# A change to a kernel

A Trainium2 kernel in raw Bass. Each change is traced through the code before it is run; then its result is given, and at the end why.

## The inputs

From the reference program:

~~~python
D_MODEL = 2048
BATCH = 1
SEQ = 256
DEPTH = 1
DEC_BATCH = 8
DEC_SEQ = 1
PAST_LEN = 2048
PAGE_SIZE = 128
D_MIX = D_MODEL
D_HGRN = D_MIX // 2
HGRN_DK = 128
HGRN_DV = 128
HGRN_HEADS = D_HGRN // HGRN_DV
D_FORGET = HGRN_HEADS * HGRN_DK
D_POOL = D_MIX - D_HGRN
POOL_WINDOWS = (2, 4, 8, 16)
N_POOL = len(POOL_WINDOWS)
D_PG = D_POOL // N_POOL
POOL_BUF = max(POOL_WINDOWS) - 1
D_IN = 2 * D_FORGET + 2 * D_HGRN + D_POOL
D_FF = -(-(8 * D_MODEL) // (3 * 256)) * 256
PLE_DIM = 256
CHUNK = 16
EPS = 1e-6
kernel_name = "hymba_hgrn2_multiscale_pool_decoder"
_drawn_inputs = setup_inputs
def setup_inputs(seed: int = 0) -> dict:
    key = jax.random.key(seed)
    ks = jax.random.split(key, 20)
    f32 = jnp.float32
    def nrm(k, shape, scale):
        return jax.random.normal(k, shape, f32) * scale
    def gain(k, shape):
        return 1.0 + 0.02 * jax.random.normal(k, shape, f32)
    return {
        'x_prompt': nrm(ks[0], (BATCH, SEQ, D_MODEL), 1.0),
        'x_sample': nrm(ks[1], (DEC_BATCH, DEC_SEQ, D_MODEL), 1.0),
        'state_hgrn': nrm(ks[2], (DEPTH, DEC_BATCH, HGRN_HEADS, HGRN_DK, HGRN_DV), 0.5),
        'state_pool': nrm(ks[3], (DEPTH, DEC_BATCH, POOL_BUF, D_POOL), 1.0),
        'p_prompt': nrm(ks[4], (DEPTH, BATCH, SEQ, PLE_DIM), 1.0),
        'p_sample': nrm(ks[5], (DEPTH, DEC_BATCH, DEC_SEQ, PLE_DIM), 1.0),
        'g_mix': gain(ks[6], (DEPTH, D_MODEL)),
        'w_in': nrm(ks[7], (DEPTH, D_MODEL, D_IN), D_MODEL ** -0.5),
        'lb_logits': nrm(ks[8], (DEPTH, D_FORGET), 0.5),
        'g_head': gain(ks[9], (DEPTH, HGRN_DV)),
        'w_pool': nrm(ks[10], (DEPTH, N_POOL, D_PG, D_PG), D_PG ** -0.5),
        'pool_scale': gain(ks[11], (DEPTH, D_POOL)),
        'w_out': nrm(ks[12], (DEPTH, D_MIX, D_MODEL), D_MIX ** -0.5),
        'g_ffn': gain(ks[13], (DEPTH, D_MODEL)),
        'w_gate_up': nrm(ks[14], (DEPTH, D_MODEL, 2 * D_FF), D_MODEL ** -0.5),
        'w_down': nrm(ks[15], (DEPTH, D_FF, D_MODEL), D_FF ** -0.5),
        'w_ple': nrm(ks[16], (DEPTH, PLE_DIM, D_MODEL), PLE_DIM ** -0.5),
        'g_ple': gain(ks[17], (DEPTH, D_MODEL)),
        'w_ple_gate': nrm(ks[18], (DEPTH, D_MODEL, D_MODEL), D_MODEL ** -0.5),
        'g_final': gain(ks[19], (D_MODEL,)),
    }
def setup_inputs(seed=0):
    import zlib
    import numpy as np
    out = dict(_drawn_inputs(seed))
    spreads = {}
    factors = {'g_head': 7.106, 'pool_scale': 5.444, 'g_ffn': 4.746, 'g_ple': 7.438, 'g_final': 2.91}
    for name, (base, spread) in spreads.items():
        noise = np.random.default_rng([zlib.crc32(name.encode()), seed]).standard_normal(out[name].shape)
        drawn = base * np.exp(spread * noise) if base else spread * noise
        out[name] = __import__('jax').numpy.asarray(drawn.astype(out[name].dtype))
    for name, factor in factors.items():
        out[name] = (out[name] * factor).astype(out[name].dtype)
    return out
~~~

## The kernel

This version passes the check below. Parts that the changes do not touch are left out, as marked.

~~~python
from contextlib import ExitStack
import numpy as np
import concourse.bass as bass
from concourse import mybir
ALU = mybir.AluOpType
ACT = mybir.ActivationFunctionType
F32 = mybir.dt.float32
F16 = mybir.dt.float16
U8 = mybir.dt.uint8
P = 128
D = 2048
KT = D // P
SEQ = 256
NSAMP = 8
TOK = SEQ + NSAMP
HEADS = 8
DK = 128
PAIRS = HEADS // 2
# ... lines 19 to 24 left out
EPS = 1e-6
LEVELS = 8
# ... lines 27 to 32 left out
WSCALE = 1024.0
NSCALE = 8.0
HSCALE = 0.25
C_N = 1.0 / (WSCALE * NSCALE)
C_FFN = C_N
# ... lines 38 to 43 stand in the diff
for _name, _n in VEC_ROWS:
    VEC_AT[_name] = (sum(n for _, n in VEC_ROWS[:len(VEC_AT)]), _n)
NVEC = sum(n for _, n in VEC_ROWS)
class Stage:
    def __init__(self, prev, groups, bpg, closed=False, vstep=None, after_pad=False, dmas=1):
# ... lines 49 to 93 left out
SIG_FFN = 6 * TPG
SIG_GATE = SIG_FFN + 2 * S_FFN.groups
IN_COLS = (0, 2, 4, 1, 3, 5, 8, 9, 6, 7)
IN_KIND = ("q", "f", "v", "q", "f", "v", "u", "u", "g", "g")
IN_HALF = (0, 0, 0, 1, 1, 1, 0, 1, 0, 1)
# ... lines 99 to 106 stand in the diff
for _b in range(IN_BLOCKS):
    for _c in range(QUADS):
        _r = _b - QUAD_AT[_c]
        if _r == 0:
            JOBS += [(f"dg_{_c}_{a}", "dve") for a in range(2)]
        elif _r in range(2, 16, 2):
            JOBS += [(f"lv_{_c}_{_r // 2 - 1}", "dve")]
        elif _r in (9, 11):
            JOBS += [(f"vt_{2 * _c + (_r - 9) // 2}", "act")]
        elif _r == 16:
            JOBS += [(f"cr_{_c}", "act")]
        elif _r in (18, 19):
            JOBS += [(f"ks_{2 * _c + _r - 18}", "act")]
        elif _r in (20, 21):
            JOBS += [(f"o_{2 * _c + _r - 20}", "act")]
        elif _r == 22:
            JOBS += [(f"sf_{_c}", "act")]
    for _p in range(PAIRS):
# ... lines 125 to 133 stand in the diff
    if _b in U_LAST_AT:
        JOBS += [(f"ut_{U_LAST_AT.index(_b)}", "act")]
    if _b == OSS_AT:
        JOBS += [("oss", "dve")]
    if _b in O_NORM_AT:
        JOBS += [(f"ot_{O_NORM_AT.index(_b)}", "dve")]
JOBS += [(f"xt_{k}", "act") for k in range(KT // 2)]
JOBS += [(f"ot_{j}", "dve") for j in range(2, PAIRS)]
JOBS += [(f"xt_{k}", "act") for k in range(KT // 2, KT)]
# ... lines 143 to 146 left out
JOB = {name: n for n, (name, _) in enumerate(JOBS)}
JOB_BANKS = 4
MASKS = P + (LEVELS - 1) * (P // 2)
def job_value(name):
    return JOB[name] + 1
def drained_value(n):
    return sum(e == JOBS[n][1] for _, e in JOBS[:n + 1])
def drain_of(name):
    return JOBS[JOB[name]][1], drained_value(JOB[name])
def build(nc, io):
    with ExitStack() as ctx:
        def sb(name, shape, dt=F32):
            return ctx.enter_context(nc.sbuf_tensor(name, shape, dt))
        def sem(name):
            return ctx.enter_context(nc.semaphore(name))
# ... lines 162 to 165 left out
        mix = sb("mix", [P, KT * TOK])
        xe = sb("xe", [P, 3 * D])
        big = sb("big", [P, 6 * HEADS * TOK])
        hid = sb("hid", [P, KT * TOK])
# ... lines 170 to 179 left out
        q_all, f_all, k_all, v_all, sg_all, u_all = (part(n) for n in range(6))
# ... lines 181 to 187 left out
        ple_smp = big[0:NSAMP, 3 * D + 2 * PLE:3 * D + 3 * PLE]
# ... lines 189 to 191 left out
        e_sq, e_ssq = mix[:, 0:TOK], mix[:, TOK:2 * TOK]
        y_tok = big[:, 0:2 * D].rearrange("p (a d) -> p a d", a=2)
        y_smp = big[0:NSAMP, 2 * D:3 * D]
        pd_hi = big[:, 0:HEADS * TOK // 2].bitcast(F16).rearrange("p (k t) -> p k t", t=TOK)
        pd_lo = big[:, HEADS * TOK // 2:HEADS * TOK].bitcast(F16).rearrange("p (k t) -> p k t", t=TOK)
# ... lines 197 to 204 stand in the diff
        u_last = hid[0:POOL_BUF + NSAMP, 3136:4160]
# ... lines 206 to 211 stand in the diff
        a32 = sb("a32", [P, 2, TOK])
        tg32 = sb("tg32", [P, 2, TOK])
        ident = sb("ident", [P, P])
        ones = sb("ones", [P, P])
        ident16 = sb("ident16", [P, P], F16)
        masks = sb("masks", [P, MASKS], U8)
        rcnt = sb("rcnt", [P, 4, 16])
        win_sel = sb("win_sel", [NSAMP * POOL_BUF, 4, NSAMP])
# ... lines 220 to 228 left out
        rt = sb("rt", [P, HEADS * 2])
        ss_o = sb("ss_o", [P, HEADS, 2])
        rs_o = sb("rs_o", [P, HEADS, 2])
        o_smp = sb("o_smp", [P, HEADS, NSAMP])
        o_sq = sb("o_sq", [P, HEADS, NSAMP])
        o_ms = sb("o_ms", [P, HEADS, NSAMP])
# ... lines 235 to 240 left out
        wrk = ctx.enter_context(nc.psum_tensor("wrk", [P, JOB_BANKS, 512], F32))
        landed = [sem(f"landed{s}") for s in range(RAW_SLOTS)]
        hi_done, lo_done, used = sem("hi_done"), sem("lo_done"), sem("used")
        acc_done, acc_free = sem("acc_done"), sem("acc_free")
        gate_ready = sem("gate_ready")
        job_done = sem("job_done")
        drained = {"act": sem("drained_act"), "dve": sem("drained_dve")}
        x_in = [sem("x_in0"), sem("x_in1"), sem("x_in_smp")]
        id_in, c_in, v_in, p_in, buf_in = sem("id_in"), sem("c_in"), sem("v_in"), sem("p_in"), sem("buf_in")
        state_in = [sem("state_in0"), sem("state_in1")]
        state_out = [sem("state_out0"), sem("state_out1")]
        stored, buf_stored = sem("stored"), sem("buf_stored")
# ... lines 253 to 258 stand in the diff
        mix_tmp, mix_hi, mix_ready = sem("mix_tmp"), sem("mix_hi"), sem("mix_ready")
        chain = sem("chain")
        esum_ready, hsq_ready, diag_ready = sem("esum_ready"), sem("hsq_ready"), sem("diag_ready")
        out_chain, ffn_chain, down_chain, gate_chain = (sem(n) for n in ("out_chain", "ffn_chain", "down_chain", "gate_chain"))
        e_rstd, e_ready, osq_ready, kv4_ready, xn_bc, rs_final = sem("e_rstd"), sem("e_ready"), sem("osq_ready"), sem("kv4_ready"), sem("xn_bc"), sem("rs_final")
        y_scaled = sem("y_scaled")
        rs0_ready, xn_act = sem("rs0_ready"), sem("xn_act")
        ff_ready, hg_ready, xn_o = sem("ff_ready"), sem("hg_ready"), sem("xn_o")
# ... lines 267 to 269 left out
        def y_out(eng, k, scaled):
            name = f"yt_{k}"
            eng.wait_ge(job_done, job_value(name))
# ... lines 273 to 275 left out
            scaled(y_smp[:, cols], ps[0:NSAMP, SEQ:SEQ + P], rs[0:NSAMP, 2:3] if k >= Y_EARLY else 1.0).then_inc(drained[JOBS[JOB[name]][1]], 1)
# ... lines 277 to 279 left out
        def rows(ap):
# ... lines 281 to 286 left out
        def _(sp):
# ... lines 288 to 309 left out
            sp.dma_start(x_tok[:, 1, :], io["x_prompt"][0, P:SEQ, :]).then_inc(x_in[1], 16)
# ... lines 311 to 331 left out
            for c in range(2):
                if c == 0:
                    sp.wait_ge(y_scaled, 3)
                else:
                    sp.wait_ge(drained["dve"], drain_of(f"yt_{KT - 2}")[1])
                    sp.wait_ge(drained["act"], drain_of(f"yt_{KT - 1}")[1])
# ... lines 338 to 344 left out
            sp.wait_ge(state_out[0], 16 * PAIRS)
            sp.wait_ge(state_out[1], 16 * PAIRS)
        @block.gpsimd
        def _(pool):
# ... lines 349 to 370 left out
                last = nc.gpsimd.memset(win[n][:, :, 0:WPAD], 0.0)
            last.then_inc(zero_ready, 1)
            for p in range(PAIRS):
                for h in (2 * p, 2 * p + 1):
                    pool.wait_ge(drained["dve"], drain_of(f"ou_{p}_3")[1])
# ... lines 376 to 383 stand in the diff
                    pool.wait_ge(job_done, job_value("sb"))
                    nc.gpsimd.memset(kv_wide[1], 0.0).then_inc(zero_ready, 1)
            pool.wait_ge(drained["act"], drain_of("ut_1")[1])
            pool.dma_start(io["new_pool_prompt"][0, 0, :, :], u_last[0:POOL_BUF, :]).then_inc(buf_stored, 16)
            pool.dma_start(io["new_pool_sample"][0, :, POOL_BUF - 1, :], u_last[POOL_BUF:, :]).then_inc(buf_stored, 16)
        @block.scalar
        def _(act):
# ... lines 391 to 415 left out
            def wait_job(name):
                act.wait_ge(job_done, job_value(name))
# ... lines 418 to 426 left out
            act.wait_ge(mean_ready, 1)
            nc.scalar.activation(rs[:], rs[:], ACT.Sqrt).then_inc(rstd_ready, 1)
            act.wait_ge(rs0_ready, 1)
            nc.scalar.activation(xn_tok[:, 1, :], x_tok[:, 1, :], ACT.Copy, scale=rs[:, 1:2]).then_inc(xn_act, 1)
# ... lines 431 to 438 left out
            nc.scalar.activation(lbt[:, 1, :], lbt[:, 0, :], ACT.Exp).then_inc(rstd_ready, 1)
# ... lines 440 to 448 left out
            def quad_part(c, r):
                if r in (9, 11):
                    name = f"vt_{2 * c + (r - 9) // 2}"
                    wait_job(name)
                    nc.scalar.activation(v_tok[:, r - 9:r - 7], wrk[:, JOB[name] % JOB_BANKS, :]
                                         .rearrange("p (h a v) -> p h a v", h=2, a=2), ACT.Copy).then_inc(drained["act"], 1)
                elif r == 16:
                    wait_job(f"cr_{c}")
                    nc.scalar.activation(scores[:, 2], wrk[:, JOB[f"cr_{c}"] % JOB_BANKS, :]
                                         .rearrange("p (h t) -> p h t", h=4), ACT.Copy).then_inc(drained["act"], 1)
                elif r in (18, 19):
                    name = f"ks_{2 * c + r - 18}"
                    wait_job(name)
                    nc.scalar.activation(k_end_tok[:, 2 * r - 36:2 * r - 34], wrk[:, JOB[name] % JOB_BANKS, :]
                                         .rearrange("p (h a v) -> p h a v", h=2, a=2), ACT.Copy).then_inc(drained["act"], 1)
                elif r in (20, 21):
                    p = 2 * c + r - 20
                    wait_job(f"o_{p}")
                    if p:
                        act.wait_ge(drained["act"], drain_of(f"o_{p - 1}")[1])
# ... lines 469 to 473 left out
                    nc.scalar.activation(o_tok[:, 2 * p:2 * p + 2], o_ps, ACT.Copy).then_inc(drained["act"], 1)
                elif r == 22:
# ... lines 476 to 478 left out
                    nc.scalar.activation(s_final[:], wrk[:, JOB[f"sf_{c}"] % JOB_BANKS, :]
                                         .rearrange("p (h v) -> p h v", h=4), ACT.Copy).then_inc(drained["act"], 1)
                    act.wait_ge(drained["act"], drain_of(f"sf_{c}")[1])
                    act.dma_start(io["new_hgrn_prompt"][0, 0, 4 * c:4 * c + 4].rearrange("h d v -> d h v"), s_final[:])\
                        .then_inc(sf_out, 16)
# ... lines 484 to 494 stand in the diff
                    .then_inc(drained["act"], 1)
            def mix_high(j):
                act.wait_ge(mix_tmp, j + 1)
                nc.scalar.activation(m_hi[:, 2 * j:2 * j + 2, 0:SEQ], (a32, tg32)[j % 2][:, :, 0:SEQ], ACT.Copy)\
                    .then_inc(mix_hi, 1)
            for b in range(IN_BLOCKS):
# ... lines 501 to 508 left out
                for p in range(PAIRS):
                    sample_part(p, b - SAMPLE_AT[p])
                if b in U_LAST_AT:
                    n = U_LAST_AT.index(b)
                    wait_job(f"ut_{n}")
                    nc.scalar.activation(u_last[:, n * 512:(n + 1) * 512],
                                         wrk[0:POOL_BUF + NSAMP, JOB[f"ut_{n}"] % JOB_BANKS, :], ACT.Copy)\
                        .then_inc(drained["act"], 1)
# ... lines 517 to 528 stand in the diff
                for b in (2 * j, 2 * j + 1):
                    split(S_OUT, 0, b)
                for n in range(TPG):
                    wait_tile(act, S_POOL, 0, n, j)
# ... lines 533 to 538 stand in the diff
            for j in range(2, PAIRS):
                mix_high(j)
            for k in range(KT // 2, KT):
                x_tile(k)
            def square_h(i):
# ... lines 544 to 552 left out
            for j in range(4):
# ... lines 554 to 558 left out
                if j == 0:
                    act.wait_ge(mean_ready, 4)
                    nc.scalar.activation(rs[:], rs[:], ACT.Sqrt).then_inc(rstd_ready, 1)
                for k in ((), range(0, 2), range(2, 6), range(6, KT))[j]:
                    act.wait_ge(xn_ready, 2 + k + 1)
                    nc.scalar.activation(n_hi[:, k, :], ntmp(k), ACT.Copy).then_inc(n_hi_ready, 1)
# ... lines 565 to 567 left out
            act.wait_ge(mean_ready, 5)
            nc.scalar.activation(rstd_bc, rstd_bc, ACT.Sqrt).then_inc(rstd_ready, 1)
# ... lines 570 to 584 left out
            act.wait_ge(mean_ready, 6)
            nc.scalar.activation(rs[:], rs[:], ACT.Sqrt).then_inc(rstd_ready, 1)
            act.wait_ge(rs_final, 1)
            act.wait_ge(drained["dve"], drain_of(f"yt_{Y_EARLY - 2}")[1])
            act.wait_ge(drained["act"], drain_of(f"yt_{Y_EARLY - 1}")[1])
# ... lines 590 to 593 left out
        def _(dve):
            links = [0]
            stt, ts, tt = nc.vector.scalar_tensor_tensor, nc.vector.tensor_scalar, nc.vector.tensor_tensor
            def link(ins):
                if isinstance(ins, str):
                    dve.wait_ge(drained["dve"], drain_of(ins)[1])
                    return
                links[0] += 1
                ins.then_inc(chain, 1)
                dve.wait_ge(chain, links[0])
            def split(st, i, j):
                dve.wait_ge(hi_done, st.block(i, j) + 1)
                stt(lo[:, st.hl_slot(j), :], raw[:, st.raw_slot(j), :], WSCALE, hi[:, st.hl_slot(j), :],
                    ALU.mult, ALU.subtract).then_inc(lo_done, 1)
# ... lines 608 to 616 left out
            def wait_job(name):
                dve.wait_ge(job_done, job_value(name))
            def newton(r, v, tmp):
                link(stt(tmp, r, -0.5, r, ALU.mult, ALU.mult))
                link(tt(tmp, tmp, v, ALU.mult))
                return stt(r, tmp, 1.5, r, ALU.add, ALU.mult)
# ... lines 623 to 633 left out
            def drain(ins, name):
                ins.then_inc(drained["dve"], 1)
                return name
            def bank(name):
                return wrk[:, JOB[name] % JOB_BANKS, :]
# ... lines 639 to 644 left out
            newton(rs[:], ss[:], rt[:, 0:3]).then_inc(rs0_ready, 1)
# ... lines 646 to 648 left out
            ts(xn_smp, x_smp, rs[0:NSAMP, 2:3], None, ALU.mult).then_inc(xn_ready, 1)
            ts(xn_tok[:, 0, :], x_tok[:, 0, :], rs[:, 0:1], None, ALU.mult).then_inc(xn_ready, 1)
            wait_job("vec")
            drain(nc.vector.tensor_copy(vec[:], bank("vec")[:, 0:NVEC]), "vec")
            dve.wait_ge(drained["dve"], 1)
# ... lines 654 to 660 left out
            tt(lbt[:, 0, :], v("lb_logits"), v("lb_logits"), ALU.subtract).then_inc(const_ready, 1)
            dve.wait_ge(const_ready, 2)
            split(S_IN, 0, 0)
            for k in range(KT):
# ... lines 665 to 667 left out
                drain(stt(n_lo[:, k, :], bank(f"n1_{k}")[:, 0:TOK], gm8[:, k:k + 1], n_hi[:, k, :],
                          ALU.mult, ALU.subtract), f"n1_{k}")
            dve.wait_ge(rstd_ready, 2)
# ... lines 671 to 678 left out
            for k in range(2):
                wait_job(f"pt_{k}")
                link(ts(pt_hi[:, k, :], bank(f"pt_{k}")[:, 0:TOK], NSCALE, None, ALU.mult))
                drain(stt(pt_lo[:, k, :], bank(f"pt_{k}")[:, 0:TOK], NSCALE, pt_hi[:, k, :],
# ... lines 683 to 687 left out
            def evict_in(i):
# ... lines 689 to 691 left out
                for n in range(TPG):
# ... lines 693 to 698 left out
                    else:
                        dst, scale = (q_all, C_N * QSCALE) if IN_KIND[i] == "q" else (sg_all, C_N)
                        stt(dst[:, k, :], acc[:, n, 0:TOK], scale, gate_t[:, n, :], ALU.mult, ALU.mult).then_inc(acc_free, 1)
            def halves(x, l):
                return x.rearrange("p h (n s k) -> p h n s k", s=2, k=1 << l)
            def level(c, l):
                hs, size = slice(4 * c, 4 * c + 4), 1 << l
                q, k, f = (halves(x[:, hs, 0:SEQ], l) for x in (q_all, k_all, f_all))
                shape = [P, 4, SEQ // (2 * size), size]
                wait_job(f"lv_{c}_{l}" if l < LEVELS - 1 else f"cr_{c}")
                dve.wait_ge(tot_ready, 7 * c + l)
                if l < LEVELS - 1:
                    tt(q[:, :, :, 1], q[:, :, :, 1], f[:, :, :, 0, 0:1].to_broadcast(shape), ALU.mult).then_inc(lev_ready, 1)
                tt(k[:, :, :, 0], k[:, :, :, 0], f[:, :, :, 1, 0:1].to_broadcast(shape), ALU.mult).then_inc(lev_ready, 1)
            def level_total(c, l):
                f = halves(f_all[:, 4 * c:4 * c + 4, 0:SEQ], l)
                dve.wait_ge(lev_ready, 16 * c + 2 * l + 3)
                tt(f[:, :, :, 0, 0], f[:, :, :, 0, 0], f[:, :, :, 1, 0], ALU.mult).then_inc(tot_ready, 1)
            def pair_states(p, bs):
                for h in range(2):
                    dve.wait_ge(state_in[h], 16 * (p + 1))
                for bb in bs:
                    name = f"ou_{p}_{bb}"
                    wait_job(name)
                    for n in range(4):
                        h, b = n // 2, 4 * (n % 2) + bb
                        s = state[:, h, b, :]
                        last = stt(s, s, f_all[:, 2 * p + h, SEQ + b:SEQ + b + 1], bank(name)[:, n * P:(n + 1) * P],
                                   ALU.mult, ALU.add)
                    drain(last, name)
            def sample_halves(c):
# ... lines 730 to 735 stand in the diff
                link(nc.vector.tensor_copy(wide[1][:, :, :, 0:4:2], src[1]))
                tt(wide[0][:, :, :, 2:4], src[0], wide[0][:, :, :, 0:2], ALU.subtract)
                tt(wide[1][:, :, :, 1:4:2], src[1], wide[1][:, :, :, 0:4:2], ALU.subtract).then_inc(kv4_ready, 1)
            def take_diagonal(c):
                if c:
# ... lines 741 to 743 left out
                for a in range(2):
                    wait_job(f"dg_{c}_{a}")
                    drain(nc.vector.copy_predicated(scores[:, a], masks[:, 0:P].unsqueeze(1).to_broadcast([P, 4, P]),
                                                    bank(f"dg_{c}_{a}").rearrange("p (h t) -> p h t", h=4)), f"dg_{c}_{a}")
            def take_scores(c, l):
                name = f"lv_{c}_{l}"
                dve.wait_ge(drained["dve"], drain_of(f"lv_{c}_{l - 1}" if l else f"dg_{c}_1")[1])
                at = scores[:, 0:2].rearrange("p a h t -> p (a h) t")
                if l == LEVELS - 2:
                    drain(nc.vector.tensor_copy(at[0:64, :, 64:P], bank(name)[0:64, :].rearrange("p (a k) -> p a k", a=8)),
# ... lines 754 to 758 left out
                drain(nc.vector.copy_predicated(
# ... lines 760 to 762 left out
            def quad_update(c, r):
                if r == 0:
                    wait_job(f"dg_{c}_1")
                    q = q_all[:, 4 * c:4 * c + 4, 0:SEQ]
                    tt(q, q, f_all[:, 4 * c:4 * c + 4, 0:SEQ], ALU.mult).then_inc(lev_ready, 1)
                elif r in range(2, 18, 2):
                    level(c, r // 2 - 1)
            def quad_rest(c, r):
                if r == 1:
                    take_diagonal(c)
                elif r in range(2, 16, 2):
                    level_total(c, r // 2 - 1)
# ... lines 775 to 786 stand in the diff
                    dve.wait_ge(pool_ready, g)
                wait_job(f"ut_{g // 2}")
                dst = win[0]
                nc.vector.tensor_copy(dst[:, :, WPAD:WPAD + 1], u[:, :, 0:1])
                link(tt(dst[:, :, WPAD + 1:], u[:, :, 1:SEQ], u[:, :, 0:SEQ - 1], ALU.add))
                m, n = 2, 1
                while m < w:
                    last, dst = dst, win[n % 2]
                    link(tt(dst[:, :, WPAD:], last[:, :, WPAD:], last[:, :, WPAD - m:WPAD - m + SEQ], ALU.add))
                    m, n = 2 * m, n + 1
                link(stt(dst[:, :, WPAD:WPAD + 16], dst[:, :, WPAD:WPAD + 16], float(w),
                         rcnt[:, g, :].unsqueeze(1).to_broadcast([P, 2, 16]), ALU.mult, ALU.mult))
                stt(u, dst[:, :, WPAD:], 1.0 / w, u, ALU.mult, ALU.subtract).then_inc(pool_ready, 1)
# ... lines 800 to 808 left out
            def o_normalised(h):
                for a in range(2):
                    ts(o_tok[:, h, a, :], o_tok[:, h, a, :], rs_o[:, h, a:a + 1], None, ALU.mult).then_inc(xn_o, 1)
            def mix_part(j):
                wait_job(f"ot_{j}")
                if j >= 2:
                    dve.wait_ge(drained["dve"], drain_of(f"ot_{j - 2}")[1])
                stt((a32, tg32)[j % 2][:, :, 0:SEQ], bank(f"ot_{j}").rearrange("p (h t) -> p h t", h=2), gh8[:, 0:1],
                    sg_all[:, 2 * j:2 * j + 2, 0:SEQ], ALU.mult, ALU.mult).then_inc(mix_tmp, 1)
            def mix_low(j, done):
                dve.wait_ge(mix_hi, done)
                dve.wait_ge(mix_tmp, j + 1)
                drain(tt(m_lo[:, 2 * j:2 * j + 2, 0:SEQ], (a32, tg32)[j % 2][:, :, 0:SEQ],
                         m_hi[:, 2 * j:2 * j + 2, 0:SEQ], ALU.subtract), f"ot_{j}")
            for b in range(IN_BLOCKS):
# ... lines 824 to 829 left out
                elif b + AHEAD < IN_BLOCKS + S_POOL.bpg:
                    split(S_POOL, 0, b + AHEAD - IN_BLOCKS)
                for c in range(QUADS):
                    quad_rest(c, b - QUAD_AT[c])
                for p in range(PAIRS):
                    sample_rest(p, b - SAMPLE_AT[p])
                if b in (24, 48):
                    sample_halves(b // 24 - 1)
# ... lines 838 to 868 stand in the diff
                    wait_job(f"sf_{QUADS - 1}")
                    mix_low(O_NORM_AT.index(b - 1), O_NORM_AT.index(b - 1) + 1)
            for j in range(2):
                for b in (2 * j, 2 * j + 1):
                    split(S_OUT, 0, b)
                for n in range(TPG):
                    k = TPG * j + n
# ... lines 876 to 882 stand in the diff
            for j in range(2, PAIRS):
                mix_part(j)
            for j in range(2, PAIRS):
                mix_low(j, HEADS + j + 1)
            dve.wait_ge(drained["dve"], drain_of(f"ot_{PAIRS - 1}")[1])
            dve.wait_ge(drained["act"], drain_of(f"xt_{KT - 1}")[1])
            nc.vector.memset(h_ssq, 0.0).then_inc(out_chain, TPG)
            def evac_out(i):
                for n in range(TPG):
                    wait_tile(dve, S_OUT, i, n)
                    h = tile_of(h_all, i, n)
                    stt(h, acc[:, n, 0:TOK], C_N, h, ALU.mult, ALU.add).then_inc(acc_free, 1)
                for n in range(TPG):
                    dve.wait_ge(hsq_ready, i * TPG + (n + 1))
                    dve.wait_ge(out_chain, i * TPG + (TPG + n))
                    tt(h_ssq, h_ssq, gate_t[:, n, :], ALU.add).then_inc(out_chain, 1)
# ... lines 899 to 903 left out
            wait_job("hs")
            token_rstd("hs", 5).then_inc(xn_bc, 1)
# ... lines 906 to 908 left out
            ts(diag_smp, ident[0:NSAMP, 0:NSAMP], rs[0:NSAMP, 2:3], None, ALU.mult).then_inc(diag_ready, 1)
            split(S_FFN, 0, 1)
            wait_job("hb")
            for k in range(KT + 2):
                if k < KT:
# ... lines 914 to 919 left out
                    if k == KT - 1:
                        dve.wait_ge(xn_ready, 2 + KT)
                        drain(nc.vector.memset(e_ssq, 0.0), "hb")
                if k >= 2:
                    dve.wait_ge(n_hi_ready, KT + k - 1)
                    tt(n_lo[:, k - 2, :], ntmp(k - 2), n_hi[:, k - 2, :], ALU.subtract).then_inc(n_ready, 1)
            def evac_ffn(i):
                for n in range(2):
                    dve.wait_ge(gate_ready, i * 2 + (SIG_FFN + n + 1))
                    stt(tg32[:, n, :], acc[:, n, 0:TOK], C_FFN, gate_t[:, n, :], ALU.mult, ALU.mult).then_inc(acc_free, 1)
                dve.wait_ge(acc_free, S_FFN.tile(i, 2))
                for n in range(2):
                    wait_tile(dve, S_FFN, i, 2 + n)
                    stt(a32[:, n, :], acc[:, 2 + n, 0:TOK], C_FFN, tg32[:, n, :], ALU.mult, ALU.mult).then_inc(acc_free, 1)
                dve.wait_ge(acc_free, S_FFN.tile(i, 4))
                fh = ff_hi[:, bass.ds(i * 2, 2), :]
                ts(fh, a32[:], 1.0, None, ALU.mult).then_inc(ffn_chain, 1)
                dve.wait_ge(ffn_chain, i + 1)
                tt(ff_lo[:, bass.ds(i * 2, 2), :], a32[:], fh, ALU.subtract).then_inc(ff_ready, 1)
            def square_e(i):
                e = tile_of(e_all, i, 0) if isinstance(i, int) else e_all[:, bass.ds(i, 1)].rearrange("p a t -> p (a t)")
                tt(e_sq, e, e, ALU.mult).then_inc(esum_ready, 1)
                dve.wait_ge(esum_ready, i * 2 + 1)
                tt(e_ssq, e_ssq, e_sq, ALU.add).then_inc(esum_ready, 1)
# ... lines 944 to 956 left out
            def evac_down(i):
                for n in range(TPG):
                    wait_tile(dve, S_DOWN, i, n)
                    h, nh = tile_of(h_all, i, n), tile_of(n_hi, i, n)
                    stt(h, acc[:, n, 0:TOK], C_FF, h, ALU.mult, ALU.add).then_inc(acc_free, 1)
                    dve.wait_ge(acc_free, S_DOWN.tile(i, n) + 1)
                    ts(nh, h, HSCALE, None, ALU.mult).then_inc(down_chain, 1)
                    dve.wait_ge(down_chain, i * TPG + (n + 1))
                    stt(tile_of(n_lo, i, n), h, HSCALE, nh, ALU.mult, ALU.subtract).then_inc(n_ready, 1)
# ... lines 966 to 1009 left out
            dve.wait_ge(drained["act"], drain_of(f"yt_{Y_EARLY - 1}")[1])
            dve.wait_ge(drained["dve"], drain_of(f"yt_{Y_EARLY - 2}")[1])
            ts(y_smp[:, 0:Y_EARLY * P], y_smp[:, 0:Y_EARLY * P], rs[0:NSAMP, 2:3], None, ALU.mult).then_inc(y_scaled, 1)
            ts(y_tok[:, 0, 0:Y_EARLY * P], y_tok[:, 0, 0:Y_EARLY * P], rs[:, 0:1], None, ALU.mult).then_inc(y_scaled, 1)
            y_part(range(Y_EARLY, KT, 2))
        @block.tensor
        def _(pe):
            mm = nc.tensor.matmul
# ... lines 1018 to 1050 left out
            def job(name):
                n = JOB[name]
                if n >= JOB_BANKS:
                    pe.wait_ge(drained[JOBS[n - JOB_BANKS][1]], drained_value(n - JOB_BANKS))
# ... lines 1055 to 1061 left out
            nc.tensor.transpose(job("vec")[:, 0:NVEC], vec_rows, ident[0:NVEC, 0:NVEC]).then_inc(job_done, 1)
            pe.wait_ge(xn_ready, 2)
            pe.wait_ge(xn_act, 1)
            def n_transposes(c):
                for k in range(4 * c, 4 * c + 4):
                    tokens_to_features(job(f"n1_{k}"), xn_tok, xn_smp, k).then_inc(job_done, 1)
            n_transposes(0)
            def first_jobs(j):
                if j < 3:
                    n_transposes(j + 1)
                if j == 3:
                    pe.wait_ge(p_in, 32)
                    for k in range(2):
                        tokens_to_features(job(f"pt_{k}"), ple_tok, ple_smp, k).then_inc(job_done, 1)
                pe.wait_ge(drained["dve"], drain_of(f"n1_{2 * j + 1}")[1])
            stream(S_IN, 0, n_hi, n_lo, ready=first_jobs)
            def sample_kv(p):
                pe.wait_ge(kv4_ready, p // 2 + 1)
                out = job(f"kv_{p}").bitcast(F16)
                for n in range(8):
# ... lines 1082 to 1085 left out
                    if n == 7:
                        last.then_inc(job_done, 1)
                    yield
            def prompt_v(p):
                out = job(f"vt_{p}")
                for n in range(4):
                    last = nc.tensor.transpose(out[:, n * P:(n + 1) * P],
                                               v_all[:, 2 * p + n // 2, (n % 2) * P:(n % 2 + 1) * P], ident[:])
# ... lines 1094 to 1110 stand in the diff
                    out = job(f"dg_{c}_{a}")
                    for h in range(4):
                        s = slice(a * P, (a + 1) * P)
                        last = mm(out[:, h * P:(h + 1) * P], k_all[:, 4 * c + h, s], q_all[:, 4 * c + h, s],
                                  start=True, stop=True)
                        if h == 3:
                            last.then_inc(job_done, 1)
                        yield
            def level_scores(c, l):
                out = job(f"lv_{c}_{l}")
                pe.wait_ge(lev_ready, 16 * c + 1 + 2 * l)
                for a in range(2):
# ... lines 1123 to 1134 stand in the diff
            def cross_scores(c):
                out = job(f"cr_{c}")
                pe.wait_ge(lev_ready, 16 * c + 15)
                for h in range(4):
                    last = mm(out[:, h * P:(h + 1) * P], k_all[:, 4 * c + h, 0:P], q_all[:, 4 * c + h, P:SEQ],
                              start=True, stop=True)
                    if h == 3:
                        last.then_inc(job_done, 1)
                    yield
            def end_keys(p):
                out = job(f"ks_{p}")
                pe.wait_ge(lev_ready, 16 * (p // 2) + 16)
                for n in range(4):
                    last = nc.tensor.transpose(out[:, n * P:(n + 1) * P],
                                               k_all[:, 2 * p + n // 2, (n % 2) * P:(n % 2 + 1) * P], ident[:])
                    if n == 3:
                        last.then_inc(job_done, 1)
                    yield
            def pair_out(p):
                c = p // 2
                out = job(f"o_{p}")
                pe.wait_ge(drained["dve"], drain_of(f"lv_{c}_{LEVELS - 2}")[1])
                pe.wait_ge(drained["act"], drain_of(f"cr_{c}")[1])
                for h in range(2):
# ... lines 1159 to 1165 left out
                    if h == 1:
                        last.then_inc(job_done, 1)
                    yield
            def end_states(c):
                out = job(f"sf_{c}")
                pe.wait_ge(drained["act"], drain_of(f"ks_{2 * c + 1}")[1])
                for h in range(4):
# ... lines 1173 to 1175 left out
                    if h == 3:
                        last.then_inc(job_done, 1)
                    yield
            def quad_jobs(c, r):
# ... lines 1180 to 1185 left out
                elif r == 16:
                    yield from cross_scores(c)
                elif r in (18, 19):
                    yield from end_keys(2 * c + r - 18)
                elif r in (20, 21):
                    yield from pair_out(2 * c + r - 20)
                elif r == 22:
                    yield from end_states(c)
# ... lines 1194 to 1211 stand in the diff
                out = job("sb")
                for k in range(8):
                    last = mm(out[:, k * NSAMP:(k + 1) * NSAMP], buf_tok[:, k * P:(k + 1) * P], win_sel[:, k // 2, :],
                              start=True, stop=True)
                    if k == 7:
                        last.then_inc(job_done, 1)
                    yield
            def last_u(n):
                pe.wait_ge(acc_free, (7 + n) * TPG)
                out = job(f"ut_{n}")
                for k in range(4):
                    last = nc.tensor.transpose(out[0:POOL_BUF + NSAMP, k * P:(k + 1) * P],
                                               u_all[:, 4 * n + k, SEQ - POOL_BUF:TOK], ident[:])
                    if k == 3:
                        last.then_inc(job_done, 1)
                    yield
            def sample_sums():
                out = job("oss")
                pe.wait_ge(osq_ready, 1)
                mm(out[:, 0:64], ones[:], o_sq[:].rearrange("p h b -> p (h b)"), start=True, stop=True).then_inc(job_done, 1)
                yield
            def o_features(j):
                out = job(f"ot_{j}")
                pe.wait_ge(xn_o, 4 * (j + 1))
                for n in range(4):
                    last = nc.tensor.transpose(out[:, n * P:(n + 1) * P], o_tok[:, 2 * j + n // 2, n % 2, :], ident[:])
                    if n == 3:
                        last.then_inc(job_done, 1)
                    yield
            def x_features(ks):
                for k in ks:
                    tokens_to_features(job(f"xt_{k}"), x_tok, x_smp, k).then_inc(job_done, 1)
# ... lines 1244 to 1262 left out
            for k in range(KT // 2):
                tokens_to_features(job(f"xt_{k}"), x_tok, x_smp, k).then_inc(job_done, 1)
            def out_ready(j):
                if j == 0:
                    pe.wait_ge(acc_free, S_POOL.t_end)
                if j == 4:
                    pe.wait_ge(drained["dve"], drain_of(f"ot_{PAIRS - 1}")[1])
# ... lines 1270 to 1281 left out
            def token_sums(name, summed, value):
# ... lines 1283 to 1287 left out
                last.then_inc(job_done, 1)
# ... lines 1289 to 1324 left out
def _constants():
    s, t = np.arange(P)[:, None], np.arange(P)[None, :]
    masks = [s == t]
    for l in range(LEVELS - 1):
        right = t[:, (t[0] >> l) % 2 == 1]
# ... lines 1330 to 1354 left out
~~~

## The check

Each version is built for the chip and then run in the instruction-level simulator with its race detector on. The run must end, and the outputs must be finite and agree with the reference within bounds. A version can fail by a data race, a semaphore race, a deadlock, NaN or inf, wrong values, a read of memory that it has not written, or a refusal by the build. The simulator fills memory that was never written with NaN and refuses most reads of bytes that still belong to an earlier tile. The race detector takes semaphore waits and drains, with what follows from them, as order. Queue order serves between TensorE's matmuls and transposes, except in the row-tile case below; on another engine it does not order a compute instruction's write after an earlier compute instruction's read, whatever the distance. It also counts as data races, when nothing orders them, two engines on one PSUM bank and 32-partition quadrant, reads included; two matmuls from different row tiles of one tiling mode into one bank and quadrant; and two Pool instructions in which different Q7 cores both read or both write the same 16 partitions, the cores being counted from each operand's start partition. A wait on an engine's compute instruction covers its earlier compute instructions. Most reads of SBUF or PSUM bytes last written under another tensor's name are refused, padding included.

## Change 1, to the kernel above

~~~diff
--- before.py
+++ after.py
@@ -38,6 +38,7 @@
 C_FF = 1.0 / WSCALE
 C_H = 1.0 / (WSCALE * HSCALE)
 QSCALE = DK ** -0.5
+Q_UP = 64.0
 VEC_ROWS = (("g_mix", KT), ("g_ffn", KT), ("g_ple", KT), ("g_final", KT),
             ("pool_scale", 8), ("lb_logits", 8), ("g_head", 1))
 VEC_AT = {}
@@ -99,8 +100,9 @@
 IN_GATED = (0, 1, 3, 4, 8, 9)
 IN_BLOCKS = S_IN.b_end
 QUAD_AT = (17, 41)
-SAMPLE_AT = (26, 36, 50, 62)
-BUF_AT, U_LAST_AT, OSS_AT, O_NORM_AT = 44, (57, 65), 70, (75, 77)
+SAMPLE_AT = (26, 38, 50, 62)
+BUF_AT, U_LAST_AT, OSS_AT, O_NORM_AT = 44, (57, 65), 77, (73, 75)
+WINDOW_AT = (58, 60, 66, 68)
 JOBS = [("vec", "dve")]
 JOBS += [(f"n1_{k}", "dve") for k in range(KT)]
 JOBS += [(f"pt_{k}", "dve") for k in range(2)]
@@ -125,9 +127,9 @@
         _r = _b - SAMPLE_AT[_p]
         if _r == 0:
             JOBS += [(f"kv_{_p}", "act")]
-        elif _r in (2, 4):
-            JOBS += [(f"ou_{_p}_{_r - 2 + j}", "dve") for j in range(2)]
-        elif _r == 6:
+        elif _r == 2:
+            JOBS += [(f"ou_{_p}_{j}", "dve") for j in range(4)]
+        elif _r == 8:
             JOBS += [(f"os_{_p}", "dve")]
     if _b == BUF_AT:
         JOBS += [("sb", "dve")]
@@ -197,8 +199,7 @@
         scores = mix[:, 0:1536].rearrange("p (a h t) -> p a h t", a=3, h=4)
         k_end_tok = mix[:, 1536:2560].rearrange("p (h a d) -> p h a d", h=4, a=2)
         v_tok = mix[:, 2560:3584].rearrange("p (h a v) -> p h a v", h=4, a=2)
-        kv_smp = [hid[:, 512 * n:512 * n + 512].bitcast(F16).rearrange("p (s h j d) -> p s h j d", s=2, h=2, j=2)
-                  for n in range(2)]
+        kv_smp = hid[:, 0:512].bitcast(F16).rearrange("p (s h j d) -> p s h j d", s=2, h=2, j=2)
         buf_tok = hid[0:NSAMP * POOL_BUF, 1024:2048]
         WPAD = 16
         win = [hid[:, 2048 + 544 * n:2592 + 544 * n].rearrange("p (h t) -> p h t", h=2) for n in range(2)]
@@ -206,6 +207,10 @@
         kv_wide = [hid[:, n:n + 1024].bitcast(F16).rearrange("p (s c r) -> p s c r", s=2, r=32) for n in (3136, 1024)]
         sb_sum = sb("sb_sum", [P, 8, NSAMP])
         state = sb("state", [P, 2, NSAMP, P])
+        s16 = sb("s16", [P, 2, NSAMP, P], F16)
+        s_hi = (s16[:, 0], hid[:, 512:1024].bitcast(F16).rearrange("p (b v) -> p b v", b=NSAMP))
+        s_lo = (s16[:, 1], mix[:, 3584:4096].bitcast(F16).rearrange("p (b v) -> p b v", b=NSAMP))
+        q16 = sb("q16", [P, HEADS, NSAMP, 2], F16)
         s_final = sb("s_final", [P, 4, P])
         o_tok = sb("o_tok", [P, HEADS, 2, P])
         gate_t = sb("gate_t", [P, TPG, TOK])
@@ -253,6 +258,7 @@
         const_ready = sem("const_ready")
         sq_ready, mean_ready, rstd_ready, xn_ready = sem("sq_ready"), sem("mean_ready"), sem("rstd_ready"), sem("xn_ready")
         n_hi_ready, n_ready = sem("n_hi_ready"), sem("n_ready")
+        q16_ready, s_hi_ready, s_lo_ready = sem("q16_ready"), sem("s_hi_ready"), sem("s_lo_ready")
         lev_ready, tot_ready, zero_ready = sem("lev_ready"), sem("tot_ready"), sem("zero_ready")
         sf_out = sem("sf_out")
         pool_ready, pd_hi_ready, pd_ready = sem("pool_ready"), sem("pd_hi_ready"), sem("pd_ready")
@@ -376,8 +382,8 @@
                     pool.dma_start(io["new_hgrn_sample"][0, :, h, :, :].rearrange("b d v -> d b v"),
                                    state[:, h % 2, :, :]).then_inc(state_out[h % 2], 16)
                 if p + 1 < PAIRS:
-                    pool.wait_ge(job_done, job_value(f"os_{p}"))
                     for h in (2 * p + 2, 2 * p + 3):
+                        pool.wait_ge(s_lo_ready, h - 1)
                         pool.wait_ge(state_out[h % 2], 16 * (p + 1))
                         load_state(h)
                 if p == 1:
@@ -484,11 +490,17 @@
             def sample_part(p, r):
                 if r == 0:
                     wait_job(f"kv_{p}")
-                    if p >= 2:
-                        wait_job(f"ou_{p - 2}_3")
-                    nc.scalar.activation(kv_smp[p % 2], wrk[:, JOB[f"kv_{p}"] % JOB_BANKS, :].bitcast(F16)
+                    if p:
+                        wait_job(f"ou_{p - 1}_3")
+                    nc.scalar.activation(kv_smp, wrk[:, JOB[f"kv_{p}"] % JOB_BANKS, :].bitcast(F16)
                                          .rearrange("p (s h j d) -> p s h j d", s=2, h=2, j=2), ACT.Copy)\
                         .then_inc(drained["act"], 1)
+                elif r in (4, 5):
+                    h = 2 * p + r - 4
+                    act.wait_ge(drained["dve"], drain_of(f"ou_{p}_3")[1])
+                    if p:
+                        wait_job(f"os_{p - 1}")
+                    nc.scalar.activation(s_hi[h % 2], state[:, h % 2], ACT.Copy).then_inc(s_hi_ready, 1)
             def x_tile(k):
                 wait_job(f"xt_{k}")
                 nc.scalar.activation(h_all[:, k, :], wrk[:, JOB[f"xt_{k}"] % JOB_BANKS, 0:TOK], ACT.Copy)\
@@ -517,12 +529,10 @@
                 if b == 70:
                     act.wait_ge(pool_ready, len(WINDOWS))
                     act.wait_ge(pd_ready, 1)
-                    wait_job(f"os_{PAIRS - 1}")
                     nc.scalar.activation(pd_hi, pd_all, ACT.Copy, scale=NSCALE).then_inc(pd_hi_ready, 1)
-                if b == 72:
-                    act.wait_ge(mean_ready, 3)
+                if b == 65:
+                    act.wait_ge(mean_ready, 2)
                     nc.scalar.activation(rs_o[:], rs_o[:], ACT.Sqrt).then_inc(rstd_ready, 1)
-                    nc.scalar.activation(o_sq[:], o_sq[:], ACT.Sqrt).then_inc(rstd_ready, 1)
                 if b in O_NORM_AT:
                     mix_high(O_NORM_AT.index(b))
             for j in range(2):
@@ -533,6 +543,8 @@
                     k = TPG * j + n
                     nc.scalar.activation(m_hi[:, 8 + k, :], acc[:, n, 0:TOK], ACT.Copy, scale=ps8[:, k:k + 1])\
                         .then_inc(mix_hi, 1)
+            act.wait_ge(mean_ready, 3)
+            nc.scalar.activation(o_sq[:], o_sq[:], ACT.Sqrt).then_inc(rstd_ready, 1)
             act.wait_ge(buf_stored, 16 * 3)
             for k in range(KT // 2):
                 x_tile(k)
@@ -730,6 +742,9 @@
                 hs, wide = slice(4 * c, 4 * c + 4), kv_wide[c]
                 dve.wait_ge(acc_free, TPG * (3 * c + 3))
                 dve.wait_ge(zero_ready, c + 1)
+                q_s = q_all[:, hs, SEQ:TOK]
+                link(ts(q16[:, hs, :, 0], q_s, Q_UP, None, ALU.mult))
+                stt(q16[:, hs, :, 1], q_s, Q_UP, q16[:, hs, :, 0], ALU.mult, ALU.subtract).then_inc(q16_ready, 1)
                 src = [x[:, hs, SEQ:TOK].unsqueeze(3).to_broadcast([P, 4, NSAMP, 2]) for x in (k_all, v_all)]
                 wide = [wide[:, n].rearrange("p (h b) r -> p h b r", h=4) for n in range(2)]
                 nc.vector.tensor_copy(wide[0][:, :, :, 0:2], src[0])
@@ -775,12 +790,18 @@
                 elif r in range(3, 17, 2):
                     take_scores(c, (r - 3) // 2)
             def sample_rest(p, r):
-                if r in (2, 4):
-                    pair_states(p, (r - 2, r - 1))
-                elif r == 6:
+                if r in (2, 3):
+                    pair_states(p, (2 * r - 4, 2 * r - 3))
+                elif r in (5, 6):
+                    h = 2 * p + r - 5
+                    dve.wait_ge(s_hi_ready, h + 1)
+                    tt(s_lo[h % 2], state[:, h % 2], s_hi[h % 2], ALU.subtract).then_inc(s_lo_ready, 1)
+                elif r == 8:
                     wait_job(f"os_{p}")
-                    drain(nc.vector.tensor_copy(o_smp[:, 2 * p:2 * p + 2, :],
-                                                bank(f"os_{p}")[:, 0:16].rearrange("p (h b) -> p h b", h=2)), f"os_{p}")
+                    parts = bank(f"os_{p}")[:, 0:4 * NSAMP].rearrange("p (h b s) -> p h b s", h=2, s=2)
+                    hs = slice(2 * p, 2 * p + 2)
+                    link(nc.vector.tensor_copy(o_smp[:, hs, :], parts[:, :, :, 1]))
+                    drain(tt(o_smp[:, hs, :], o_smp[:, hs, :], parts[:, :, :, 0], ALU.add), f"os_{p}")
             def window(g):
                 w, u = WINDOWS[g], u_all[:, 2 * g:2 * g + 2, 0:SEQ]
                 if g:
@@ -838,31 +859,31 @@
                 if b == BUF_AT:
                     wait_job("sb")
                     drain(nc.vector.tensor_copy(sb_sum[:].rearrange("p k b -> p (k b)"), bank("sb")[:, 0:64]), "sb")
-                if b in (58, 60, 66, 67):
-                    window((58, 60, 66, 67).index(b))
+                if b in WINDOW_AT:
+                    window(WINDOW_AT.index(b))
                 if b == 65:
                     sample_windows()
-                if b == 69:
-                    dve.wait_ge(drained["dve"], drain_of(f"os_{PAIRS - 1}")[1])
-                    tt(o_sq[:], o_smp[:], o_smp[:], ALU.mult).then_inc(osq_ready, 1)
+                if b == 64:
                     dve.wait_ge(drained["act"], drain_of(f"o_{PAIRS - 1}")[1])
                     link(ts(ss_o[:], ss_o[:], 1.0 / P, EPS, ALU.mult, ALU.add))
                     nc.vector.reciprocal(rs_o[:], ss_o[:]).then_inc(mean_ready, 1)
-                if b == OSS_AT + 1:
-                    wait_job("oss")
-                    link(drain(ts(o_ms[:], bank("oss")[:, 0:64].rearrange("p (h b) -> p h b", b=NSAMP), 1.0 / P, EPS,
-                                  ALU.mult, ALU.add), "oss"))
-                    nc.vector.reciprocal(o_sq[:], o_ms[:]).then_inc(mean_ready, 1)
+                if b == 67:
+                    dve.wait_ge(rstd_ready, 3)
+                    link(newton(rs_o[:], ss_o[:], rt[:].rearrange("p (h a) -> p h a", a=2)))
+                if b == 72:
                     dve.wait_ge(pd_hi_ready, 1)
                     stt(pd_lo, pd_all, NSCALE, pd_hi, ALU.mult, ALU.subtract).then_inc(pd_ready, 1)
-                if b == 73:
-                    dve.wait_ge(rstd_ready, 4)
-                    link(newton(rs_o[:], ss_o[:], rt[:].rearrange("p (h a) -> p h a", a=2)))
-                    link(newton(o_sq[:], o_ms[:], sb_sum[:]))
-                    tt(o_smp[:], o_smp[:], o_sq[:], ALU.mult).then_inc(osq_ready, 1)
-                if 73 <= b < 77:
-                    o_normalised(2 * (b - 73))
-                    o_normalised(2 * (b - 73) + 1)
+                    dve.wait_ge(drained["dve"], drain_of(f"os_{PAIRS - 1}")[1])
+                    tt(o_sq[:], o_smp[:], o_smp[:], ALU.mult).then_inc(osq_ready, 1)
+                if b == OSS_AT:
+                    wait_job("oss")
+                    link(drain(ts(o_ms[:], bank("oss")[:, 0:64].rearrange("p (h b) -> p h b", b=NSAMP), 1.0 / P,
+                                  EPS * Q_UP * Q_UP, ALU.mult, ALU.add), "oss"))
+                    nc.vector.reciprocal(o_sq[:], o_ms[:]).then_inc(mean_ready, 1)
+                if b in (67, 69, 70, 71):
+                    h = 2 * (67, 69, 70, 71).index(b)
+                    o_normalised(h)
+                    o_normalised(h + 1)
                 if b in O_NORM_AT:
                     mix_part(O_NORM_AT.index(b))
                 if b - 1 in O_NORM_AT:
@@ -876,7 +897,9 @@
                     dve.wait_ge(mix_hi, k + 3)
                     stt(m_lo[:, 8 + k, :], acc[:, n, 0:TOK], ps8[:, k:k + 1], m_hi[:, 8 + k, :],
                         ALU.mult, ALU.subtract).then_inc(acc_free, 1)
-            dve.wait_ge(osq_ready, 2)
+            dve.wait_ge(rstd_ready, 4)
+            link(newton(o_sq[:], o_ms[:], sb_sum[:]))
+            link(tt(o_smp[:], o_smp[:], o_sq[:], ALU.mult))
             link(stt(o_smp[:], o_smp[:], gh8[:, 0:1], sg_all[:, :, SEQ:TOK], ALU.mult, ALU.mult))
             link(nc.vector.tensor_copy(m_hi[:, 0:HEADS, SEQ:TOK], o_smp[:]))
             tt(m_lo[:, 0:HEADS, SEQ:TOK], o_smp[:], m_hi[:, 0:HEADS, SEQ:TOK], ALU.subtract).then_inc(mix_ready, 1)
@@ -1094,17 +1117,15 @@
                     if n == 3:
                         last.then_inc(job_done, 1)
                     yield
-            def outer(p, bs):
-                if bs[0] == 0:
-                    pe.wait_ge(drained["act"], drain_of(f"kv_{p}")[1])
-                for bb in bs:
+            def outer(p):
+                pe.wait_ge(drained["act"], drain_of(f"kv_{p}")[1])
+                for bb in range(4):
                     out = job(f"ou_{p}_{bb}")
                     rows = slice(32 * bb, 32 * bb + 4)
                     for n in range(4):
-                        kv = kv_smp[p % 2][rows, :, n // 2, n % 2, :]
-                        last = mm(out[:, n * P:(n + 1) * P], kv[:, 0], kv[:, 1], start=True, stop=True)
+                        last = mm(out[:, n * P:(n + 1) * P], kv_smp[rows, 0, n // 2, n % 2, :],
+                                  kv_smp[rows, 1, n // 2, n % 2, :], start=True, stop=True)
                     last.then_inc(job_done, 1)
-                    yield
             def diagonal(c):
                 pe.wait_ge(acc_free, TPG * (3 * c + 2))
                 for a in range(2):
@@ -1123,12 +1144,9 @@
                     for h in range(4):
                         at, n = a * P, 4 * a + h
                         k, q = k_all[:, 4 * c + h, at:at + P], q_all[:, 4 * c + h, at:at + P]
-                        if l == LEVELS - 2:
-                            last = mm(out[0:64, n * 64:(n + 1) * 64], k[:, 0:64], q[:, 64:P], start=True, stop=True)
-                        else:
-                            right = q.rearrange("p (n s k) -> p n s k", s=2, k=1 << l)[:, :, 1]
-                            last = mm(out[:, n * 64:(n + 1) * 64].rearrange("p (n k) -> p n k", k=1 << l), k, right,
-                                      start=True, stop=True)
+                        right = q.rearrange("p (n s k) -> p n s k", s=2, k=1 << l)[:, :, 1]
+                        last = mm(out[:, n * 64:(n + 1) * 64].rearrange("p (n k) -> p n k", k=1 << l), k, right,
+                                  start=True, stop=True)
                         if n == 7:
                             last.then_inc(job_done, 1)
                         yield
@@ -1194,18 +1212,20 @@
             def sample_jobs(p, r):
                 if r == 0:
                     yield from sample_kv(p)
-                elif r in (2, 4):
-                    yield from outer(p, (r - 2, r - 1))
-                elif r == 6:
+                elif r == 2:
+                    outer(p)
+                    yield
+                elif r == 8:
                     out = job(f"os_{p}")
-                    pe.wait_ge(drained["dve"], drain_of(f"ou_{p}_3")[1])
+                    pe.wait_ge(q16_ready, p // 2 + 1)
+                    pe.wait_ge(s_lo_ready, 2 * p + 2)
                     for n in range(2 * NSAMP):
                         h, b = n // NSAMP, n % NSAMP
-                        last = mm(out[:, n:n + 1], state[:, h, b, :], q_all[:, 2 * p + h, SEQ + b:SEQ + b + 1],
-                                  start=True, stop=True)
-                        if n == 2 * NSAMP - 1:
-                            last.then_inc(job_done, 1)
-                        yield
+                        mm(out[:, 2 * n:2 * n + 2], s_hi[h][:, b, :], q16[:, 2 * p + h, b, 0:2], start=True, stop=False)
+                        last = mm(out[:, 2 * n:2 * n + 1], s_lo[h][:, b, :], q16[:, 2 * p + h, b, 0:1],
+                                  start=False, stop=True)
+                    last.then_inc(job_done, 1)
+                    yield
             def buffer_sums():
                 pe.wait_ge(buf_in, 16)
                 pe.wait_ge(c_in, 16 * 3)
~~~

### Trace

**Step 1. The hunks, in order.**
- `Q_UP = 64.0`: new constant.
- Schedule: pair 1 starts at block 38, `OSS_AT` 77, `O_NORM_AT` (73, 75), new `WINDOW_AT`.
- `JOBS`: four `ou` jobs at r=2, `os` at r=8. This changes the bank rotation.
- `kv_smp`: one buffer, hid 0:512.
- New `s16`, `s_hi`, `s_lo` (parts of hid 512:1024 and mix 3584:4096) and `q16`.
- Semaphores `q16_ready`, `s_hi_ready`, `s_lo_ready`.
- Pool: state reload gated by `s_lo_ready`.
- ACT: kv guard, `s_hi` copies at r=4,5, `os_3` wait removed at b=70, `rs_o` Sqrt at 65, `o_sq` Sqrt after the pool loop.
- DVE: `q16` halves, states at r=2,3, `s_lo` at 5,6, two-part `os` sum, normalisation moved.
- PE: `outer` in one yield, uniform level matmul, fp16 `os` matmuls.

**Step 2. Job order against drain order.** `drained_value` counts names in `JOBS`, so DVE must drain in that order. For pair 0: `lv_0_4` is issued at 27 and taken at 28 by `quad_rest`, ahead of `sample_rest`. Then `ou_0_0,1` drain at 28 and `ou_0_2,3` at 29; `lv_0_5` is issued at 29 and taken at 30. `os_0` is at 34, after `lv_0_6` at 32. Pair 1: `ou_1` at 40 and 41, `dg_1` taken at 42, `lv_1_0` then `sb` at 44, `lv_1_1` then `os_1` at 46. Pair 2: `lv_1_4` then `ou_2_0,1` at 52, `ou_2_2,3` at 53, `lv_1_5` at 54, `os_2` at 58. Pair 3: 64, 65, `os_3` at 70. The tail drains `ot_0` at 74, `ot_1` at 76, `oss` at 77, matching 73, 75, 77 in `JOBS`. The counts agree.

**Step 3. Can issuing four `ou` jobs at once starve a bank?** `job` waits for the drain of n-4. `ou_0_0..3` need `vt_0`, `kv_0`, `lv_0_4`, `vt_1`; the first, second and fourth are ACT drains, and `lv_0_4` is drained before `pair_states` at 28. `ou_1_0..3` need `o_0`, `o_1`, `kv_1`, `sf_0`; `ou_3_0..3` need `o_2`, `o_3`, `kv_3`, `sf_1`, all ACT. Next, `lv_0_5` needs only `ou_0_0`, and `dg_1_1`, awaited by `quad_update` at 41, needs only `ou_1_1`, drained at 40. `ut_1` needs `ou_3_0`. No cycle appears in the printed lines.

**Step 4. Can the new handshake lock?** ACT at 30 waits `drain_of("ou_0_3")`, given by DVE at 29. DVE at 31 waits `s_hi_ready` 1, at 32 waits 2. PE `os_0` at 34 waits `s_lo_ready` 2. Pair 3: ACT 66 and 67, DVE 67 and 68 (values 7, 8), PE 70 (value 8). Every edge points to a smaller block. DVE at 64 waits for ACT's `o_3` of block 62; ACT at 65 waits `mean_ready` 2 from DVE 64; DVE at 67 waits `rstd_ready` 3. Prefetch lines are left out; the forward order gives no evidence against them.

**Step 5. Buffers reused across pairs.** `s_hi[h % 2]` is rewritten after `wait_job(f"os_{p - 1}")`. `s_lo` has no such wait, yet its write waits `s_hi_ready` h+1, raised behind that ACT wait, so the PE read is covered. `kv_smp` is overwritten only after `ou_{p-1}_3`; a wait on that covers the earlier matmuls. Within one `outer` call the four row tiles write four different banks, so no cross-tile bank collision follows among them; earlier matmuls into the same bank are covered by `job`'s wait for the drain of n-4.

**Step 6. State reload.** For h=2 Pool waits `s_lo_ready` 1, and for h=3 waits 2. DVE's subtraction for head 0 follows ACT's copy, so both readers of `state[:, 0]` are finished; `state_out` covers the store. PE no longer reads `state`, so losing the `os_p` wait costs nothing. Pool at p=1 needs `s_lo_ready` 4, given at DVE block 44, before `sample_halves(1)` at 48 wants `zero_ready` 2.

**Step 7. The removed `os_3` wait before `pd_hi`.** `pd_hi` is written over `q_all`. Old `os_3` read `q_all`; the new one reads `q16`. Remaining readers of `q_all` include `cr_1`, awaited by ACT itself, and DVE's `q16` computation at 48, covered by `pool_ready` 4 from later DVE work. `pd_lo` at DVE 72 follows `pd_hi_ready`.

**Step 8. Overlaps in hid and mix.** hid 512:1024 lies between `kv_smp` (ends 512) and `buf_tok`/`kv_wide[1]` (starts 1024). mix 3584:4096 starts where `v_tok` ends, inside 4224 columns. Sizes: 512 fp32 columns make 1024 fp16, equal to 8×128. The layout of `m_hi`, `m_lo`, `h_all` is left out, but their writers follow either DVE's `os_3` drain at 72 or ACT's waits on `ot`/`xt` jobs, which PE issues after `os_3`. Names match for the views; `s16` and `q16` are written before their reads.

**Step 9. The fp16 matmuls.** For n=0: start on columns 0:2 writes s_hi·q_hi and s_hi·q_lo; then column 0 accumulates s_lo·q_hi with `start=False`. For n=1, columns 2:4 start. The PSUM page of the Trainium skill says a start clears bits over the whole bank, not data; group 0 is already complete, so its sums survive, and group 1's second matmul follows its own start. Column 2n+1 never sees `stop=True` itself; the same page gives the last flag no effect on hardware, and does not say how the simulator treats it. At n=15 columns 30:32 end the 32 that DVE reads. The copy and the add each take one PSUM input, with `link` between them.

**Step 10. Are the values the same?** Column sum is s·64q less the s_lo·q_lo term, negligible. `o_smp` is 64 times larger; the mean square is 4096 times larger, and `EPS * Q_UP * Q_UP` scales eps alike, so normalisation removes it. `q16` reads sample columns after `acc_free` TPG·(3c+3); level updates touch only 0:SEQ. q·64 and the state sit comfortably within fp16.

**Step 11. Level 6.** With k=64, `right` is `q[:, 64:128]` and output has 128 rows instead of 64. `take_scores` reads rows 0:64; those rows use the same k columns 0:64. The extra rows go unread.

**Step 12. Moved normalisation.** `mean_ready`: rs_o gives 2, oss gives 3; `rstd_ready` gives 3 at ACT 65 and 4 after the pool loop. `xn_o` reaches 4 at 67, 8 at 69, 16 at 71; `ot_0` needs 4, `ot_1` 8. `osq_ready` now reaches only 1, and its second waiter is removed. `mix_part(0)` at 73 reads `sg_all` of group 8; the eviction line is left out, but `ot_0` on PE comes during group 9, whose accumulators are those of group 8. `sb_sum` as scratch is last needed by `sample_windows` at 65.

**Step 13. Legality and space.** The DVE and ACT operands are SBUF fp16/fp32 or one fp32 PSUM input, starting at partition 0. Growth is 4096 + 256 bytes per partition; the total cannot be formed.

**Step 14. Forecast.** No fault was found. The riskiest new access is the `s_lo` rewrite against PE's `os_{p-1}` read, closed by `wait_job(f"os_{p - 1}")` through `s_hi_ready`. Residual doubt lies in the hidden prefetch lines and the space total. The version is expected to pass.

Verdict before the run: it passes the check (chance of passing: 83 in 100).

### Result

The version passed the check. It also gave the right result on a Trainium2 chip.

## Why change 1 passed

A near version failed with a data race:

~~~text
RaceCondition: Single-core race (core 0)
READ(state) without proper synchronization with prior op WRITE(state) which is DVE instruction #135, but this READ is only synchronized with DVE instructions through #134. The current op is SDMA packets on SWDGE queue 0 (qPoolDynamic) engines 0,1,2,3,4,5,6,7,8,9,10,11,12,13,14,15 (#16 on engine 0).
[cut]
~~~

From that version to this one:

~~~diff
--- before.py
+++ after.py
@@ -101,6 +101,6 @@
 IN_BLOCKS = S_IN.b_end
 QUAD_AT = (17, 41)
-SAMPLE_AT = (26, 38, 50, 61)
-BUF_AT, U_LAST_AT, OSS_AT, O_NORM_AT = 44, (57, 65), 74, (73, 75)
+SAMPLE_AT = (26, 38, 50, 62)
+BUF_AT, U_LAST_AT, OSS_AT, O_NORM_AT = 44, (57, 65), 77, (73, 75)
 WINDOW_AT = (58, 60, 66, 68)
 JOBS = [("vec", "dve")]
@@ -130,5 +130,5 @@
         elif _r == 2:
             JOBS += [(f"ou_{_p}_{j}", "dve") for j in range(4)]
-        elif _r == 9:
+        elif _r == 8:
             JOBS += [(f"os_{_p}", "dve")]
     if _b == BUF_AT:
@@ -496,6 +496,6 @@
                                          .rearrange("p (s h j d) -> p s h j d", s=2, h=2, j=2), ACT.Copy)\
                         .then_inc(drained["act"], 1)
-                elif r in (5, 6):
-                    h = 2 * p + r - 5
+                elif r in (4, 5):
+                    h = 2 * p + r - 4
                     act.wait_ge(drained["dve"], drain_of(f"ou_{p}_3")[1])
                     if p:
@@ -530,5 +530,4 @@
                     act.wait_ge(pool_ready, len(WINDOWS))
                     act.wait_ge(pd_ready, 1)
-                    wait_job(f"os_{PAIRS - 1}")
                     nc.scalar.activation(pd_hi, pd_all, ACT.Copy, scale=NSCALE).then_inc(pd_hi_ready, 1)
                 if b == 65:
@@ -792,11 +791,11 @@
                     take_scores(c, (r - 3) // 2)
             def sample_rest(p, r):
-                if r in (2, 4):
-                    pair_states(p, (r - 2, r - 1))
-                elif r in (6, 7):
-                    h = 2 * p + r - 6
+                if r in (2, 3):
+                    pair_states(p, (2 * r - 4, 2 * r - 3))
+                elif r in (5, 6):
+                    h = 2 * p + r - 5
                     dve.wait_ge(s_hi_ready, h + 1)
                     tt(s_lo[h % 2], state[:, h % 2], s_hi[h % 2], ALU.subtract).then_inc(s_lo_ready, 1)
-                elif r == 9:
+                elif r == 8:
                     wait_job(f"os_{p}")
                     parts = bank(f"os_{p}")[:, 0:4 * NSAMP].rearrange("p (h b s) -> p h b s", h=2, s=2)
@@ -1217,5 +1216,5 @@
                     outer(p)
                     yield
-                elif r == 9:
+                elif r == 8:
                     out = job(f"os_{p}")
                     pe.wait_ge(q16_ready, p // 2 + 1)
~~~

The easiest break is the drain count. `drained_value` counts DVE names by their position in `JOBS`, while `drain` increments one semaphore in DVE's own order; a wait names the right instruction only if both orders agree. This rule comes from the code.

With `QUAD_AT` 17 and pair 0 at 26, `JOBS` holds `ou_0_0` to `ou_0_3` at block 28 and `lv_0_5` at 29. DVE takes `lv_0_5` at block 30, in `quad_rest`, ahead of `sample_rest`. In this version `if r in (2, 3):` drains `ou_0_2` and `ou_0_3` at 29, so the orders agree.

The near version had `if r in (2, 4):`, which put them at 30, behind `lv_0_5`. The fourth count from `ou_0_0` was then `ou_0_2`, and Pool's `drain_of(f"ou_{p}_3")` let the store of `state` go before `ou_0_3` had written. The message fits: a `qPoolDynamic` read of `state`, synchronised through #134 but not with DVE write #135. Likely #134 is the last `stt` of `ou_0_2` and #135 the first of `ou_0_3`; the message does not name them.

The original kernel also drained at r=2 and 4, but its `JOBS` listed the second two `ou` jobs at r=4, after `lv_0_5`.

The trace in hindsight. Step 2 decided it: it compared drain order with `JOBS` and placed `ou_0_2,3` at 29, before `lv_0_5` at 30.

Step 4, "Every edge points to a smaller block", is false: DVE's `wait_job(f"os_{p}")` at r=8 waits for a PE job of the same r=8, block 34 for pair 0. Step 8, "`os_3` drain at 72", is false: it drains at 70; block 72 holds the wait. Its "ACT's waits on `ot`/`xt` jobs" is also loose: in the printed lines ACT's `mix_high` waits on `mix_tmp`, which DVE raises after its own `ot` wait. Step 13's "one fp32 PSUM input" does not hold for ACT's copy to `kv_smp`, which reads PSUM through `.bitcast(F16)`. The other recounted numbers hold.

Steps 4, 8 and 12 leaned on left-out lines: the prefetches, the layout of `m_hi` and `h_all`, the group 8 eviction, and the body of `sample_windows`. The pass settles the doubts about prefetch and space for this build. Step 14 named the `s_lo` rewrite as riskiest; the near run shows the drain count broke.

To carry over. When a change regroups jobs in a list whose positions give semaphore values, compare the list's order with the order in which the engine drains them, including calls within one block.
